# A change to a kernel

A Trainium2 kernel in Tile. Each change is traced through the code before it is run; then its result is given, and at the end why.

## The inputs

From the reference program:

~~~python
D_MODEL = 1024
BATCH = 1
SEQ = 1024
DEPTH = 2
N_META = 16
NORM_EPS = 1e-6
SSM_D_INNER = 2 * D_MODEL
SSM_HEAD_DIM = 64
SSM_HEADS = SSM_D_INNER // SSM_HEAD_DIM
SSM_GROUPS = 4
SSM_HEADS_PER_GROUP = SSM_HEADS // SSM_GROUPS
SSM_STATE = 128
SSM_CONV = 4
SSM_CHUNK = 256
SSM_CONV_DIM = SSM_D_INNER + 2 * SSM_GROUPS * SSM_STATE
SSM_IN_DIM = SSM_D_INNER + SSM_CONV_DIM + SSM_HEADS
SB_HEAD_DIM = 64
SB_HEADS = D_MODEL // SB_HEAD_DIM
SB_WIDTH = SB_HEADS * SB_HEAD_DIM
SB_Q_BLOCK = 128
D_FF = 256 * ((8 * D_MODEL // 3 + 255) // 256)
FFN_CONV = 3
kernel_name = 'hybrid_ssd_stickbreaking_yoco'
_drawn_inputs = setup_inputs
def setup_inputs(seed: int = 0) -> dict:
    key = jax.random.key(seed)
    ks = jax.random.split(key, 32)
    n_a = DEPTH // 2
    n_b = DEPTH - n_a
    f32 = jnp.float32
    def nrm(k, shape, scale):
        return jax.random.normal(k, shape, f32) * scale
    def gain(k, shape):
        return 1.0 + 0.02 * jax.random.normal(k, shape, f32)
    dt0 = jnp.exp(jax.random.uniform(ks[6], (n_a, SSM_HEADS), f32, np.log(1e-3), np.log(1e-1)))
    dt_bias = dt0 + jnp.log(-jnp.expm1(-dt0))
    return {
        'x': jax.random.normal(ks[0], (BATCH, SEQ, D_MODEL), f32),
        'meta_tokens': nrm(ks[1], (N_META, D_MODEL), 1.0),
        'ssd_norm': gain(ks[2], (n_a, D_MODEL)),
        'ssd_w_in': nrm(ks[3], (n_a, D_MODEL, SSM_IN_DIM), D_MODEL ** -0.5),
        'ssd_conv_w': nrm(ks[4], (n_a, SSM_CONV, SSM_CONV_DIM), SSM_CONV ** -0.5),
        'ssd_conv_b': nrm(ks[5], (n_a, SSM_CONV_DIM), 0.02),
        'ssd_dt_bias': dt_bias,
        'ssd_a_log': jnp.log(jax.random.uniform(ks[7], (n_a, SSM_HEADS), f32, 1.0, 16.0)),
        'ssd_d_skip': jax.random.uniform(ks[8], (n_a, SSM_HEADS), f32, 0.5, 1.5),
        'ssd_gate_norm': gain(ks[9], (n_a, SSM_D_INNER)),
        'ssd_w_out': nrm(ks[10], (n_a, SSM_D_INNER, D_MODEL), SSM_D_INNER ** -0.5),
        'kv_norm': gain(ks[11], (D_MODEL,)),
        'w_kv': nrm(ks[12], (D_MODEL, 2 * SB_WIDTH), D_MODEL ** -0.5),
        'sb_norm': gain(ks[13], (n_b, D_MODEL)),
        'sb_w_q': nrm(ks[14], (n_b, D_MODEL, SB_WIDTH), D_MODEL ** -0.5),
        'sb_w_o': nrm(ks[15], (n_b, SB_WIDTH, D_MODEL), SB_WIDTH ** -0.5),
        'ffn_norm': gain(ks[16], (DEPTH, D_MODEL)),
        'ffn_w_up': nrm(ks[17], (DEPTH, D_MODEL, 2 * D_FF), D_MODEL ** -0.5),
        'ffn_conv_w': nrm(ks[18], (DEPTH, FFN_CONV, 2 * D_FF), FFN_CONV ** -0.5),
        'ffn_conv_b': nrm(ks[19], (DEPTH, 2 * D_FF), 0.02),
        'ffn_w_down': nrm(ks[20], (DEPTH, D_FF, D_MODEL), D_FF ** -0.5),
        'final_norm': gain(ks[21], (D_MODEL,)),
    }
def setup_inputs(seed=0):
    import zlib
    import numpy as np
    out = dict(_drawn_inputs(seed))
    spreads = {}
    factors = {'ssd_gate_norm': 3.409,
     'kv_norm': 6.223,
     'sb_norm': 8.0,
     'ffn_norm': 3.678,
     'ffn_conv_b': 3.706,
     'final_norm': 2.754}
    for name, (base, spread) in spreads.items():
        noise = np.random.default_rng([zlib.crc32(name.encode()), seed]).standard_normal(out[name].shape)
        drawn = base * np.exp(spread * noise) if base else spread * noise
        out[name] = jnp.asarray(drawn.astype(out[name].dtype))
    for name, factor in factors.items():
        out[name] = (out[name] * factor).astype(out[name].dtype)
    return out
~~~

## The kernel

This version passes the check below. Parts that the changes do not touch are left out, as marked.

~~~python
from contextlib import ExitStack
from itertools import chain, cycle
import concourse.bass as bass
import concourse.tile as tile
from concourse import mybir
from concourse._compat import with_exitstack
F32 = mybir.dt.float32
F32R = mybir.dt.float32r
AF = mybir.ActivationFunctionType
ALU = mybir.AluOpType
P = 128
D = 1024
KD = D // P
META = 16
SEQ = 1024
L = META + SEQ
EPS = 1e-6
CB = 116
CH = [(c * CB, min(CB, L - c * CB)) for c in range(9)]
TT = [(0, 348), (348, 348), (696, 344)]
# ... lines 21 to 26 left out
HB = 2
FW = 264
ORG = META - HB
# ... lines 30 to 35 left out
KF = FF // P
PAIRS = 8
# ... lines 38 to 40 left out
EARLY = 2
NW = 8
SUMS = ((6, 1), (3, 6), (7, 6), (3, 5), (5, 7)), ((4, 7), (2, 1))
ORD = ((0, 0), (1, 0), (0, 1), (1, 1), (0, 2), (1, 2))
XC = [(c * P, min(P, L - c * P)) for c in range(9)]
XG = [(0, 3 * P), (3 * P, 3 * P), (6 * P, L - 6 * P)]
XB, SQD = 9, (1, 4, 7)
SCALE = 0.125
_PAR = {}
_n = 0
for _name, _w in (
    ("ssd_norm", KD), ("ffn_norm0", KD), ("ffn_norm1", KD), ("kv_norm", KD), ("sb_norm", KD),
    ("gate_norm", 16), ("d_skip", 16), ("ssd_conv_b", 24), ("ssd_conv_w", 24 * 4),
# ... lines 54 to 58 left out
class Trunk:
    def __init__(self, ctx, tc, a):
        self.tc, self.nc, self.a = tc, tc.nc, a
        nc = self.nc
        self.cp = ctx.enter_context(tc.tile_pool(name="cp", bufs=1))
        self.qp = ctx.enter_context(tc.tile_pool(name="qp", bufs=NQ))
        self.tmps = ctx.enter_context(tc.tile_pool(name="up", bufs=8))
        self.wp = ctx.enter_context(tc.tile_pool(name="wp", bufs=3))
        self.sp = ctx.enter_context(tc.tile_pool(name="sp", bufs=SMB, space=bass.MemoryType.PSUM))
# ... lines 68 to 73 stand in the diff
        return f"{s}_{self.n}"
    def Q(self, s, dt=F32):
        return self.qp.tile([P, QW], dt, tag="Q", name=self.nm(s))
    def tmp(self, s):
        return self.tmps.tile([P, TW], F32, tag="U", name=self.nm(s))
    def mm(self, s="mm"):
        return self.lp.tile([P, 512], F32, tag="mm", name=self.nm(s), bufs=2)
    def sm(self, s="sm"):
        return self.sp.tile([P, 512], F32, tag="sm", name=self.nm(s))
    def lg(self, s="lg"):
        return self.lp.tile([P, 512], F32, tag="lg", name=self.nm(s), bufs=LGB)
    def banks(self):
        return self.tc.tile_pool(name=self.nm("lp"), bufs=1, space=bass.MemoryType.PSUM)
    def ex(self, s="ex"):
        return self.sp.tile([P, 512], F32, tag="ex", name=self.nm(s), bufs=1)
    def small(self, s):
        return self.cp.tile([P, 4], F32, tag=s, name=self.nm(s), bufs=4)
    def par(self, name, i=0, w=1):
        o, _ = _PAR[name]
        return self.params[:, o + i : o + i + w]
    def consts(self):
# ... lines 95 to 102 left out
        nc.vector.tensor_tensor(self.fold, self.ident[:, :HEADS], self.ident[:, HEADS : 2 * HEADS], op=ALU.add)
        for i in (2, 3):
            nc.vector.tensor_tensor(self.fold, self.fold, self.ident[:, i * HEADS : (i + 1) * HEADS], op=ALU.add)
# ... lines 106 to 112 left out
        nc.vector.tensor_scalar(self.less_gain, self.par("ffn_norm0", 0, 2 * KD), -1.0, None, op0=ALU.mult)
# ... lines 114 to 122 left out
        w32 = self.wp.tile([P, 1024], F32, tag="w32", name=self.nm("w32"))
# ... lines 124 to 133 left out
    def mm3(self, out, wh, wl, uh, ul, first, last, joins=False):
        mm = self.nc.tensor.matmul
        mm(out, wh, uh, start=first, stop=False, skip_group_check=joins)
        mm(out, wh, ul, start=False, stop=False, skip_group_check=joins)
        mm(out, wl, uh, start=False, stop=last, skip_group_check=joins)
    def split(self, t, s, eng=None):
        nc = self.nc
        hi, lo = self.Q(s + "h", F32R), self.Q(s + "l", F32R)
        for s0, n in TT:
            c = slice(s0, s0 + n)
# ... lines 144 to 152 left out
    def ln_exp(self):
        self.tc.keep_in_program_order(self.nc.scalar.preload_act_table_set("natural_log_exp_and_others"))
    def rstd(self, accs, n, width, y=None, table=True):
        nc = self.nc
        if table:
            self.ln_exp()
        ps = self.sm("ms")
        for i, acc in enumerate(accs):
            nc.tensor.matmul(ps[:, :n], self.ones, acc[:, :n], start=i == 0, stop=i == len(accs) - 1)
        b = accs[0]
        y = self.tmp("y")[:, :n] if y is None else y
        nc.scalar.activation(y, ps[:, :n], AF.Ln, scale=1.0 / width)
        nc.scalar.activation(y, y, AF.Exp, scale=-0.5)
        nc.vector.tensor_tensor(b[:, :n], y, y, op=ALU.mult)
        nc.vector.tensor_tensor(b[:, :n], b[:, :n], ps[:, :n], op=ALU.mult)
        nc.vector.tensor_scalar(b[:, :n], b[:, :n], -0.5 / width, 1.5, op0=ALU.mult, op1=ALU.add)
        nc.vector.tensor_tensor(y, y, b[:, :n], op=ALU.mult)
        return y
    def token_rstd(self, ss, m, k, eps=EPS, y=None):
        nc = self.nc
        b = self.small("tb")
        if y is None:
            y = self.small("ty")
            self.ln_exp()
        nc.vector.tensor_scalar(ss[:m, :k], ss[:m, :k], 1.0 / D, eps, op0=ALU.mult, op1=ALU.add)
        nc.scalar.activation(y[:m, :k], ss[:m, :k], AF.Ln)
        nc.scalar.activation(y[:m, :k], y[:m, :k], AF.Exp, scale=-0.5)
        nc.vector.tensor_tensor(b[:m, :k], y[:m, :k], y[:m, :k], op=ALU.mult)
        nc.vector.tensor_tensor(b[:m, :k], b[:m, :k], ss[:m, :k], op=ALU.mult)
        nc.vector.tensor_scalar(b[:m, :k], b[:m, :k], -0.5, 1.5, op0=ALU.mult, op1=ALU.add)
        nc.vector.tensor_tensor(y[:m, :k], y[:m, :k], b[:m, :k], op=ALU.mult)
        return y
    def square_sum(self, rows, n, width):
        nc = self.nc
        acc = None
        for i, t in enumerate(rows):
            q = self.tmp("sq")
            nc.scalar.activation(q[:, :n], t, AF.Square)
            if acc is None:
                acc = q
            elif i == 1:
                nc.vector.scalar_tensor_tensor(acc[:, :n], acc[:, :n], EPS * width / P, q[:, :n], op0=ALU.add, op1=ALU.add)
            else:
                nc.vector.tensor_tensor(acc[:, :n], acc[:, :n], q[:, :n], op=ALU.add)
        return [acc]
    def norm(self, h, j, u):
        s0, n = TT[j]
        if u is None:
            u = [(self.Q("uh", F32R), self.Q("ul", F32R)) for _ in range(KD)] + [self.rp.tile([P, QW], F32, tag="r", name=self.nm("r"))]
        rows = [h[k][:, s0 : s0 + n] for k in range(KD)]
        for k in range(KD):
            self.parts(rows[k], u[k], s0, n, None, self.nc.vector)
        sums = self.square_sum(rows, n, D)
        factor = lambda: self.rstd(sums, n, D, u[KD][:, HALO + s0 : HALO + s0 + n], j == 0)
# ... lines 207 to 211 left out
    def scaled_project(self, w, u, j, q=None, bank=None):
        s0, n = TT[j]
        ps = self.project(w, u, j, 0, bank=bank)
        q = self.tmp("q") if q is None else q
        self.nc.vector.tensor_tensor(q[:, :n], ps[:, :n], u[KD][:, HALO + s0 : HALO + s0 + n], op=ALU.mult)
        return q
    def parts(self, t, u, s0, n, g, eng=None):
        nc = self.nc
        h, l = (x[:, HALO + s0 : HALO + s0 + n] for x in u)
# ... lines 221 to 223 left out
        else:
            nc.scalar.activation(h, t, AF.Copy, scale=g)
            nc.vector.scalar_tensor_tensor(l, t, g, h.bitcast(F32), op0=ALU.mult, op1=ALU.subtract)
    def project(self, w, u, j, halo, m=P, kb=KD, bank=None):
        s0, n = TT[j]
        ps = (bank or self.mm)("pj")
        o, e = HALO + s0 - halo, HALO + s0 + n
# ... lines 231 to 234 left out
    def conv(self, ps, out, n, taps, halo, wcol, bcol, between=lambda: None, last=None):
        nc = self.nc
        o = halo - taps + 1
        nc.scalar.activation(out, ps[:, o : o + n], AF.Identity, scale=wcol(0), bias=bcol)
        between()
        for i in range(1, taps):
            to = out if last is None or i + 1 < taps else last
            nc.vector.scalar_tensor_tensor(to, ps[:, o + i : o + i + n], wcol(i), out, op0=ALU.mult, op1=ALU.add)
    def load_x(self, pool, mx):
# ... lines 244 to 247 left out
        wdt = self.wp.tile([P, 1024], F32, tag="w32", name="wdt")
        self.ln_exp()
        d = self.dp.tile([KD, P, L], F32, tag="h0_d", name="h0_d")
        r9 = mx.tile([P, 3, 3], F32, tag="r9", name="r9")
        rx = mx.tile([P, 9], F32, tag="rx", name="rx")
        dt = []
        xs = []
        for c, (t0, n) in enumerate(XC):
# ... lines 256 to 261 left out
            if c == 0:
                nc.sync.dma_start(wdt[:, : KD * H], a["w_dt"])
                v = wdt[:, : KD * H].rearrange("p (k h) -> p k h", k=KD)
                nc.gpsimd.tensor_tensor(v, v, self.par("ssd_norm", 0, KD).unsqueeze(2).to_broadcast([P, KD, H]), op=ALU.mult)
            xs.append(xt)
        u = [(self.Q("uh", F32R), self.Q("ul", F32R)) for _ in range(KD)]
        for t in (t for hl in u for t in hl):
            nc.gpsimd.tensor_copy(t[:, :HALO], self.zero)
        hs = [self.Q("h") for _ in range(KD)]
# ... lines 271 to 276 left out
        def stream(j):
            g0, gn = XG[j]
            s0, nn = TT[j]
# ... lines 280 to 286 left out
            for k in range(KD):
                pt = turned(self.lg, j, k)
# ... lines 289 to 293 left out
                if k == 0:
                    ps = self.ex("dtr")
                if k % 4 == 3:
                    for i in range(4):
                        w = (k - 3 + i) * H
                        nc.tensor.matmul(ps[i * H : i * H + H, :nn], wdt[:, w : w + H], hs[k - 3 + i][:, s0 : s0 + nn], start=k == 3, stop=k == KD - 1)
                if j == 2:
                    nc.sync.dma_start(d[k], hs[k][:, :L])
            rows = self.tmp("rows")
            if j == 2:
                nc.gpsimd.memset(rows[:, nn : 3 * CB], 0.0)
            nc.scalar.activation(rows[:, :nn], ps[:, :nn], AF.Copy)
            dt.append(rows)
            self.token_rstd(ss[:, 3 * j : 3 * j + 3], P, 3, y=rx[:, 3 * j : 3 * j + 3])
        def scaled(j):
# ... lines 309 to 311 left out
            for k in range(KD):
                self.parts(turned(self.sm, j, k), u[k], *XG[j], self.par("ssd_norm", k))
        for step, j in ORD:
            (scaled if step else stream)(j)
        rd = self.dp.tile([9, P], F32, tag="r_d", name="r_d")
        nc.sync.dma_start(rd.rearrange("c p -> p c"), rx)
        flat = rd.rearrange("c p -> (c p)")
# ... lines 319 to 329 stand in the diff
    def fetch(self, src, s, t=None, front=0):
        t = self.Q(s) if t is None else t
        self.nc.sync.dma_start(t[:, front : front + L], src)
        if front:
            self.nc.gpsimd.tensor_copy(t[:, :front], self.zero[:, :front])
        return t
    def accumulate(self, h, f, o, n, w, ks, off=0, bank=None):
        ps = (bank or (self.ex if f % 3 == 2 else self.mm))("acc")
        c, o = slice(o - off, o - off + n), slice(o, o + n)
        for i, (hi, lo) in enumerate(ks):
            wh, wl = w(i, f)
            self.mm3(ps[:, :n], wh, wl, hi[:, c], lo[:, c], i == 0, i == len(ks) - 1)
        self.nc.vector.tensor_tensor(h[f][:, o], h[f][:, o], ps[:, :n], op=ALU.add)
    def dt_path(self, parts, r9, cp):
# ... lines 344 to 352 left out
        for j, t in enumerate(parts):
            for i in range(3):
                nc.tensor.matmul(pv[:CB, i * G + j * H : i * G + j * H + H], t[:, i * CB : i * CB + CB], self.fold, start=True, stop=True, skip_group_check=True)
        rows = parts[0]
# ... lines 357 to 359 left out
        e, q, s, v = (self.tmp("dt")[R] for _ in range(4))
        tt, stt, ts = nc.vector.tensor_tensor, nc.vector.scalar_tensor_tensor, nc.vector.tensor_scalar
# ... lines 362 to 364 left out
        tt(v3, v3, bias, op=ALU.add)
        nc.scalar.activation(e, v, AF.Abs)
        nc.scalar.activation(e, e, AF.Exp, scale=-1.0)
        yield 1
        ts(q, e, 0.5, 1.0, op0=ALU.mult, op1=ALU.add)
        nc.vector.reciprocal(q, q)
        tt(s, e, q, op=ALU.mult)
        tt(e, s, s, op=ALU.mult)
        ts(q, e, 1.0 / (13 * 4**6), None, op0=ALU.mult)
        yield 1
        for c in (5, 4, 3, 2, 1):
            stt(q, q, 1.0 / ((2 * c + 1) * 4**c), e, op0=ALU.add, op1=ALU.mult)
        yield 1
        stt(q, q, 1.0, s, op0=ALU.add, op1=ALU.mult)
        stt(dt, v, 0.0, q, op0=ALU.max, op1=ALU.add)
# ... lines 380 to 383 left out
        pa, pe = self.sm("acs"), self.sm("end")
# ... lines 385 to 389 left out
        tt(dte, pe[R], acs, op=ALU.subtract)
        nc.scalar.activation(dte, dte, AF.Exp)
        yield 2
        self.acs_d = self.dp.tile([9, H, CB], F32, tag="acs_d", name="acs_d")
        self.ea_d = self.dp.tile([9, H, CB], F32, tag="ea_d", name="ea_d")
        pr = self.sm("rows")
# ... lines 396 to 398 left out
        nc.vector.tensor_copy(rows[:G, : 3 * CB], pr[:G, : 3 * CB])
        nc.scalar.activation(ea[:G, : 3 * CB], pr[:G, : 3 * CB], AF.Exp)
        for j in range(3):
            for d, t in ((self.acs_d, rows), (self.ea_d, ea)):
# ... lines 403 to 405 left out
    def in_block(self, u, col, cv, out):
        nc = self.nc
        def tile(w, j):
            s0, n = TT[j]
            ps = self.project(w, u, j, HALO, bank=self.ex if j == 2 else None)
            t = out[0][:, s0 : s0 + n]
            self.conv(ps, t, n, 4, HALO, lambda i: self.par("ssd_conv_w", cv * 4 + i), self.par("ssd_conv_b", cv), self.settle)
            self.open.append(lambda: nc.scalar.activation(t, t, AF.Silu))
        return self.a["w_in"][col // P], tile
    def in_group(self, u, g, out):
        def block(col, cv):
            row = []
            src, tile = self.in_block(u, col, cv, row)
            def first(w, j):
                if j == 0:
                    row.append(self.Q("xbc"))
                    out.append(row[0])
# ... lines 423 to 426 left out
    def gate_group(self, u, g, x, acc, later):
        nc = self.nc
        tt = nc.vector.tensor_tensor
        def block(q):
            def tile(w, j):
                s0, n = TT[j]
                ps = self.project(w, u, j, 0, bank=self.ex if j == 2 else None)
                z = self.tmp("z")
                nc.scalar.activation(z[:, :n], ps[:, :n], AF.Silu)
                self.settle()
                later(j, lambda: product(j, z))
            def product(j, z):
                s0, n = TT[j]
                xq = x[q][:, s0 : s0 + n]
                tt(xq, xq, z[:, :n], op=ALU.mult)
                self.open.append(lambda: square(j, z))
            def square(j, z):
                s0, n = TT[j]
                nc.scalar.activation(z[:, :n], x[q][:, s0 : s0 + n], AF.Square)
                if q == 0:
                    acc[j] = z
                elif q == 1:
                    nc.vector.scalar_tensor_tensor(acc[j][:, :n], acc[j][:, :n], EPS * (DI // GROUPS) / P, z[:, :n], op0=ALU.add, op1=ALU.add)
                else:
# ... lines 451 to 457 stand in the diff
        v, r = acc.pop(j)[:, :n], self.tmp("y")[:, :n]
# ... lines 459 to 474 stand in the diff
            f()
    def stream(self, blocks, w0=None):
        calls = {}
        todo = []
        for src, f in blocks:
            if src is None:
                for j in range(3):
                    calls[3 * len(todo) + 1 + j] = lambda f=f, j=j: f(j)
            else:
                todo.append((src, f))
        w = [w0 or self.load_w(todo[0][0], D)]
        for n in range(3 * len(todo)):
            i, j = divmod(n, 3)
            if j == 0:
                if i + 1 < len(todo):
                    w.append(self.load_w(todo[i + 1][0], D))
                cur = w.pop(0)
# ... lines 492 to 500 stand in the diff
        h0 = GH * g
        t0, n = CH[c]
        cc = 3 * (c % 3) + c // 3
        dk = pool.tile([P, 1024], F32, tag="D", name=self.nm("D"))
        dk = dk[:n, : GH * CB].rearrange("p (h l) -> p h l", h=GH)
        nc.sync.dma_start(dk, self.acs_d[c, h0 : h0 + GH].unsqueeze(0).to_broadcast([n, GH, CB]))
# ... lines 507 to 509 left out
            ce = pool.tile([P, GH * CB], F32, tag="E", name=self.nm("E"), bufs=2)
# ... lines 511 to 514 left out
        for i in range(GH):
            nc.scalar.activation(dk[:, i], dk[:, i], AF.Relu, scale=-1.0, bias=self.cols[:n, 1, cc, h0 + i : h0 + i + 1])
        nc.scalar.activation(dk, dk, AF.Exp, scale=-1.0)
# ... lines 518 to 521 left out
    def ssd_front(self, g, x, bt, ct, c, dk, pool):
        nc = self.nc
        h0 = GH * g
        tt = nc.vector.tensor_tensor
# ... lines 526 to 530 left out
        px = self.lg("px")
# ... lines 532 to 548 left out
    def ssd_back(self, g, x, c, dk, ce, xdt, xde, bk, state, pool):
# ... lines 550 to 555 left out
        if c < 8:
            ps = self.lg("S")
# ... lines 558 to 562 left out
            else:
                nc.vector.tensor_tensor(new, state, self.cd[:, cc, h0 : h0 + GH].unsqueeze(2).to_broadcast([P, GH, 64]), op=ALU.mult)
                nc.vector.tensor_tensor(new, new, psv, op=ALU.add)
        py = self.sm("y")
# ... lines 567 to 571 left out
                nc.tensor.matmul(y, state[:, i, :], ce[:, i, :], start=False, stop=True)
        for q in range(4):
            nc.vector.scalar_tensor_tensor(x[q][:, t0:e], x[q][:, t0:e], self.par("d_skip", 4 * g + q),
                                           py[:, q * CB : q * CB + n], op0=ALU.mult, op1=ALU.add)
        return new
    def mixer(self, mx):
        with self.tc.tile_pool(name="start", bufs=3) as pool:
# ... lines 579 to 584 stand in the diff
            def later(j, f):
                if 3 * j + 2 < len(done):
                    f()
# ... lines 588 to 598 stand in the diff
                if n in (2, 3, 4, 5, 6, 7):
                    next(dt, None)
                if n == 14:
                    w0 = self.load_w(blocks[0][0], D)
            work = self.stream(blocks, w0)
            E = mybir.EngineType
            with self.tc.manual_schedule(engines={E.PE, E.DVE, E.Activation, E.Pool}):
                ahead = self.ssd_decays(0, rows[0][5], 0, pool)
                dk, ce = next(ahead)
                for _ in range(EARLY):
                    next(work)
                for g in range(GROUPS):
                    *x, bt, ct = rows[g]
                    tiles, given = (18 - EARLY, 30, 30, 18)[g], 0
                    state = None
                    for c in range(9):
                        for _ in ahead:
                            pass
                        ops = self.ssd_front(g, x, bt, ct, c, dk, pool)
                        now = dk, ce
                        for _ in range((tiles * (c + 1) + 8) // 9 - given):
                            next(work)
                            if given == (tiles * c + 8) // 9:
                                nxt = (g, ct, c + 1) if c < 8 else (g + 1, rows[g + 1][5], 0) if g < 3 else None
                                ahead = self.ssd_decays(*nxt, pool) if nxt else iter([(None, None)])
                                dk, ce = next(ahead)
                            else:
                                next(ahead, None)
                            given += 1
                        state = self.ssd_back(g, x, c, *now, *ops, state, pool)
                        if g == 3:
                            done.append(c)
                            todo, waiting[:] = waiting[:], []
                            for w in todo:
# ... lines 633 to 652 stand in the diff
    def last_weights(self, src, pool):
        out = []
        for i in range(KD // 2):
            w32 = self.wp.tile([P, 1024], F32, tag="w32", name=self.nm("w32"))
            self.nc.sync.dma_start(w32.rearrange("p (r c) -> p r c", r=4), src[:, :, 2 * P * i : 2 * P * (i + 1)].rearrange("r p c -> p r c"))
            if i == 2:
# ... lines 659 to 666 left out
    def enter_ffn(self, layer, h, last, w0, pool):
        nc, F = self.nc, FNS[layer]
        r = self.rp.tile([P, QW], F32, tag="r", name=self.nm("r"))
        edges = [0] + [HB + F * j for j in range(1, 5)]
        if layer == 0:
            edges[0] = HB
            nc.gpsimd.tensor_copy(r[:, :HB], self.zero[:, :HB])
        tiles = [(x, y - x) for x, y in zip(edges, edges[1:])]
        d = self.dp.tile([KD, P, 4 * F], F32, tag=f"hm{layer}", name=f"hm{layer}")
        banks = cycle((self.mm, self.lg, self.ex, self.mm, self.lg))
        ms = {}
        def quarter(j, work=iter(()), pulls=()):
            ws, ops, off = last[j // 2]
            i0 = 4 - len(ops)
            o, n = tiles[j]
            ms[j] = self.sm("ms")
            group = (KD, 2, 1, 1)[j]
            for f in range(KD):
                self.accumulate(h, f, o, n, lambda i, f: tuple(w[:, i0 + i] for w in ws[f]), ops, off, next(banks))
                q = self.tmp("sq")[:, :n]
                nc.scalar.activation(q, h[f][:, o : o + n], AF.Square)
                if f % group:
                    nc.vector.tensor_tensor(total, total, q, op=ALU.add)
# ... lines 690 to 693 left out
                for _ in range(pulls[f] if pulls else 0):
                    next(work, None)
            factors(j)
            store(j)
        def factors(j):
            o, n = tiles[j]
            c = r[:, o : o + n]
            b, ps = self.tmp("y")[:, :n], ms.pop(j)[:, :n]
            if j == 0:
                self.ln_exp()
            nc.scalar.activation(c, ps, AF.Ln, scale=1.0 / D, bias=self.eps)
            nc.scalar.activation(c, c, AF.Exp, scale=-0.5)
            nc.scalar.activation(b, c, AF.Square, scale=(0.5 / D) ** 0.5)
            stt = nc.vector.scalar_tensor_tensor
            stt(b, ps, EPS * D, b, op0=ALU.add, op1=ALU.mult)
            stt(c, b, 1.5, c, op0=ALU.subtract, op1=ALU.mult)
        def rest():
            forms.append(form_tiles())
            yield from self.forms(h, r, 1, layer, forms[1][1:], pool)
        def form_tiles():
            wide = [(self.Q("bh", F32R), self.Q("bl", F32R)) for _ in range(KD // 4)]
            for x in wide[1]:
                nc.gpsimd.memset(x.bitcast(F32)[:, HB + 2 * F : 2 * FW], 0.0)
            own = {i: (self.Q("bh", F32R), self.Q("bl", F32R)) for i in (0, 2, 3, 4, 6)}
            out = {i: [tuple(x[:, k * FW : k * FW + HB + F] for x in own[i]) for k in range(KD // 2)] for i in own}
            both = [tuple(x[:, k % 2 * 2 * FW : k % 2 * 2 * FW + HB + 2 * F] for x in wide[k // 2]) for k in range(KD // 2)]
            out[1] = [tuple(x[:, : HB + F] for x in hl) for hl in both]
            out[5] = [tuple(x[:, F :] for x in hl) for hl in both]
            return out, out, both
        def store(j):
            for k in range(KD):
                nc.sync.dma_start(d[k, :, F * j : F * (j + 1)], h[k][:, HB + F * j : HB + F * (j + 1)])
        forms = [form_tiles()]
        w0 = self.up_weights(layer, 0, pool, w0)
        quarter(0)
        work = chain(self.forms(h, r, 0, layer, forms[0][1:], pool), self.scaled_tile(h, r, 2, layer))
        for j, pulls in ((1, (0, 0, 1, 1, 1, 1, 1, 1)), (2, (1, 1, 2, 2, 1, 2, 1, 2)), (3, (2,) * KD)):
            quarter(j, work, pulls)
        for _ in work:
            pass
        return d, w0, forms, rest()
    def scaled_tile(self, h, r, j, layer):
        F = FNS[layer]
        c = slice(F * j + HB * (j > 0), F * (j + 1) + HB)
# ... lines 738 to 742 left out
    def forms(self, h, r, t, layer, tiles, pool):
        nc, F = self.nc, FNS[layer]
        N, N2 = HB + F, HB + 2 * F
        tt = nc.vector.tensor_tensor
        out, both = tiles
# ... lines 748 to 758 left out
        t1, t2, t3, t4 = ({} for _ in range(4))
        if t == 0:
            scaled = self.scaled_tile(h, r, 0, layer)
            for k in half:
                next(scaled)
                parts(out[0][k], b11[k])
                yield
            for k in half:
                next(scaled)
# ... lines 768 to 774 left out
        for k in half:
            next(scaled)
            t1[k] = less(b12[k], b11[k])
            yield
        for k in half:
            next(scaled)
# ... lines 781 to 804 left out
    def up_raw(self, layer, b):
        out = [self.wp.tile([P, 1024], F32, tag="w32", name=self.nm("w32")) for _ in range(2)]
# ... lines 807 to 809 left out
    def up_sums(self, b, g, v, pool):
        H = D // 2
        tt = (self.nc.vector if b < 2 else self.nc.gpsimd).tensor_tensor
        x, y = (pool.tile([P, QW], F32, tag="x32", name=self.nm("x32"), bufs=2) for _ in range(2))
        tt(x[:, :H], v[:, :H], v[:, H:], op=ALU.add)
# ... lines 815 to 826 left out
    def up(self, layer, w0, forms, rest, pool):
        nc, F = self.nc, FNS[layer]
        tt = nc.vector.tensor_tensor
        N = HB + F
        cw, cb = f"ffn_conv_w{layer}", f"ffn_conv_b{layer}"
        d = self.dp.tile([KF, P, 4 * F], F32, tag=f"g{layer}", name=f"g{layer}")
        def block(b, t, w):
            def product(i, ps, start=True):
                wh, wl, c0 = w[i]
                for k in range(KD // 2):
                    c = slice(c0 + k * P, c0 + k * P + P)
                    self.mm3(ps[:, :N], wh[:, c], wl[:, c], *forms[t][0][i][k], start and k == 0, k == KD // 2 - 1, not start)
                return ps
            def conv(x, i, back=False):
                o = self.tmp("c")[:, :F]
                back = x[:, :F] if back else None
                self.conv(x, o, F, 3, HB, lambda q: self.par(cw, (KF * i + b) * 3 + q), self.par(cb, KF * i + b), last=back if i else None)
# ... lines 844 to 853 left out
            add = lambda o, x, y: tt(o[:, :N], x[:, :N], y[:, :N], op=ALU.add)
# ... lines 855 to 889 left out
    def down(self, layer, gd, hd, pool, after):
# ... lines 891 to 893 left out
        tt = nc.vector.tensor_tensor
# ... lines 895 to 962 left out
        acc = {}
# ... lines 964 to 968 left out
        def add(i, f, t, ps, first):
# ... lines 970 to 975 left out
        rows = range(2 * NW, KF)
        ws, us = [], {}
        def weights(b, hi, lo):
            w32 = self.wp.tile([P, 1024], F32, tag="w32", name=self.nm("w32"))
# ... lines 980 to 1003 left out
        for m in range(0, len(plan), 2):
            r, i, _ = plan[m]
# ... lines 1006 to 1032 left out
        banks = cycle((self.mm, self.mm, self.ex, self.lg, self.lg))
# ... lines 1034 to 1048 left out
    def heads(self, u, p, pool):
        nc, a = self.nc, self.a
        class Pair:
# ... lines 1052 to 1056 left out
                w32 = self.wp.tile([P, 1024], F32, tag="w32", name=self.nm("w32"))
# ... lines 1058 to 1075 left out
            def half(me, kind, j, h):
                s0, n = TT[j]
                if h == 0:
                    me.ps[kind, j] = self.pj.tile([P, 512], F32, tag="mm", name=self.nm("pj"), bufs=2)
# ... lines 1080 to 1096 left out
            def key(me, j, t):
                s0, n = TT[j]
# ... lines 1099 to 1109 left out
                    t = self.Q("qs", F32R) if j else pool.tile([P, 2 * TW], F32R, tag="qs", name=self.nm("qs"), bufs=2)
# ... lines 1111 to 1134 left out
        for j, (s0, _) in enumerate(TT):
# ... lines 1136 to 1143 left out
    def weigh(self, i, jj, qd, ks, prev, pool, ps):
# ... lines 1145 to 1147 left out
        s0 = TT[jj][0]
# ... lines 1149 to 1152 left out
        for a in range(2):
            for x, part in enumerate(qd[a]):
                nc.tensor.matmul(ps[:nt, a, :m], part[:, c0 : c0 + nt], ks[a][:, s0 : s0 + m], start=x == 0, stop=x == 1)
        for t, r in ((kp, self.rt[2]), (bt, self.rt[1])):
            nc.scalar.activation(t[:nt, :, :m], ps[:nt, :, :m], AF.Sigmoid, scale=r[:nt, i : i + 1])
# ... lines 1158 to 1168 left out
    def turn(self, i, jj, bt, wt):
# ... lines 1170 to 1172 left out
        for a in range(2):
            pt = self.sm("wT")
            for x, c in enumerate(blocks):
# ... lines 1176 to 1181 left out
    def values(self, p, chunks, v, os, od):
        nc = self.nc
        po = self.ex("po")
        for b, (i, wt) in enumerate(chunks):
            nt = CH[i][1]
            w = slice(b * CB, b * CB + nt)
            for x, c in enumerate(c for jj in range(i // 3, -1, -1) for c in range(3 * jj, min(3 * jj + 3, i + 1))):
                for a in range(2):
                    nc.tensor.matmul(po[64 * a : 64 * a + 64, w], v[: CH[c][1], c, 64 * a : 64 * a + 64], wt[a][: CH[c][1], c, :nt],
                                     start=x == 0, stop=x == i, skip_group_check=True)
        for b, (i, _) in enumerate(chunks):
            j, c0 = i // 3, (i % 3) * CB
            t0, nt = CH[i]
            if c0 == 0:
                os[p] = self.tmp("o")
            nc.scalar.activation(os[p][:, c0 : c0 + nt], po[:, b * CB : b * CB + nt], AF.Copy)
            if i % 3 == 2:
                nc.scalar.dma_start(od[p, :, TT[j][0] : t0 + nt], os[p][:, : TT[j][1]])
    def attention(self, u, pool):
        od = self.dp.tile([PAIRS, P, L], F32, tag="o_d", name="o_d")
# ... lines 1202 to 1208 left out
        both = lambda p: p.tile([P, 2, 512], F32, tag="lg2", name=self.nm("lg"))
        mine, spare = ExitStack(), ExitStack()
        self.pj = mine.enter_context(self.banks())
        def flush(n):
            if ready and (ready[-1][1] % 2 or ready[-1][1] == 8):
                p = ready[0][0]
                self.values(p, [(i, wts.pop((p, i))) for _, i in ready], pairs[p].v, os, od)
                ready.clear()
            if len(turns) > n:
                p, i, jj, bt = turns.pop(0)
                if jj == i // 3:
                    wts[p, i] = [self.Q("wt")[:, : 9 * CB].rearrange("p (c t) -> p c t", t=CB) for _ in range(2)]
                self.turn(i, jj, bt, wts[p, i])
                if jj == 0:
                    ready.append((p, i))
# ... lines 1224 to 1234 left out
        for p in range(PAIRS):
            prev = None
            for n, (i, jj) in enumerate(steps):
# ... lines 1238 to 1240 left out
                if p + 1 == PAIRS and n == 9:
                    mine.close()
                    more = spare.enter_context(self.banks())
                ps = both(more if p + 1 == PAIRS and n > 8 and n % 2 else self.lp)
                bt = self.weigh(i, jj, now[0].qd[i // 3], now[0].ks, prev, pool, ps)
                todo, late = late, []
# ... lines 1247 to 1252 left out
                for f in todo + chores[:1]:
# ... lines 1254 to 1259 left out
                turns.append((p, i, jj, bt))
# ... lines 1261 to 1264 left out
    def o_proj(self, hd, od, pool):
# ... lines 1266 to 1269 left out
        spans = (ORG, META + 2 * F), (META + 2 * F, L)
# ... lines 1271 to 1275 left out
        ops = [[x[:, ORG:L] for x in self.split(self.fetch(od[p], "o"), "o")] for p in range(first - 2)]
        ops = [ops + [part(p, 0) for p in (first - 2, first - 1)], ops]
        for f in range(KD):
            w = self.load_w(a["w_o_f"][f], first * P)
            h[f] = self.Q("h")
            self.nc.sync.dma_start(h[f][:, : L - ORG], hd[f, :, ORG:])
            if f == 4:
                w0 = self.up_sums(0, *self.up_raw(1, 0), pool)
            for j in range(4):
                o, e = (HB + F * j) * (j > 0), HB + F * (j + 1)
                self.accumulate(h, f, o, e - o, lambda i, f: (w[0][:, i * P : i * P + P], w[1][:, i * P : i * P + P]), ops[j // 2])
        ops = [part(p, 0) for p in range(first, PAIRS)], [part(p, 1) for p in range(first - 2, PAIRS)]
        ws = self.last_weights(a["w_o"][4:], pool)
        return self.enter_ffn(1, h, [(ws, ops[0], 0), (ws, ops[1], HB + 2 * F)], w0, pool)
# ... lines 1290 to 1292 left out
    def finish_tile(self, h, j):
        nc, out = self.nc, self.a["out"]
        if j == 0:
            self.gfin = self.wp.tile([P, D], F32, tag="w32", name="gfin")
            nc.sync.dma_start(self.gfin, self.a["final_norm"].to_broadcast([P, D]))
        n = FNS[1]
        s0, last = n * j, j == 3
        chunks = [(i, s0 + P * i) for i in range(n // P)]
        ss = self.small("fs")
        banks = cycle((self.lg, self.mm) if last else (self.sm,))
        def flip(t0, b):
            p = next(banks)("fin")
# ... lines 1305 to 1307 left out
        if not last:
            accs = self.square_sum([h[k][:, s0 : s0 + n] for k in range(KD)], n, D)
            pss = self.sm("fs")
            for i, _ in chunks:
                for x, acc in enumerate(accs):
                    nc.tensor.matmul(pss[:, i : i + 1], acc[:, i * P : i * P + P], self.one, start=x == 0, stop=x + 1 == len(accs))
# ... lines 1314 to 1316 left out
        else:
            s2 = self.cp.tile([P, 2, 2], F32, tag="fs2", name="fs2")
            flipped = {(i, b): flip(t0, b) for i, t0 in chunks for b in range(2)}
            for i, _ in chunks:
# ... lines 1321 to 1329 left out
            nc.vector.tensor_tensor(ss[:, :2], s2[:, 0], s2[:, 1], op=ALU.add)
# ... lines 1331 to 1337 left out
                    p = flip(t0, b)
                nc.vector.scalar_tensor_tensor(y[:, w], p, r[:, i : i + 1], self.gfin[:, w], op0=ALU.mult, op1=ALU.mult)
                if last:
                    nc.sync.dma_start(out[t0 : t0 + P, w], y[:, w])
            if not last:
                nc.sync.dma_start(out[t0 : t0 + P, :], y)
    def run(self, ctx):
# ... lines 1345 to 1354 stand in the diff
                    u = self.norm(h, j, u)
                    self.spill_tile(h, h1, *TT[j])
                    return u
                u = self.down(0, g, d, pool, to_attention)
        with tc.tile_pool(name="att", bufs=2) as pool, self.banks() as self.lp:
            E = mybir.EngineType
            with tc.manual_schedule(engines={E.PE, E.DVE, E.Activation, E.Pool}):
                od = self.attention(u, pool)
        with tc.tile_pool(name="ff1", bufs=2) as pool, self.banks() as self.lp:
            d, *forms = self.o_proj(h1, od, pool)
            g = self.up(1, *forms, pool)
# ... lines 1366 to 1416 left out
~~~

## The check

Each version is built for the chip and then run in the instruction-level simulator with its race detector on. The run must end, and the outputs must be finite and agree with the reference within bounds. A version can fail by a data race, a semaphore race, a deadlock, NaN or inf, wrong values, a read of memory that it has not written, or a refusal by the build. The simulator fills memory that was never written with NaN and refuses most reads of bytes that still belong to an earlier tile. Tile gives a tile its slot at its first write; tiles of one tag take their slots in the order in which the code first writes them, while other ready work may be reordered; a deadlock over slots is found when the kernel is built.

## Change 1, to the kernel above

~~~diff
--- before.py
+++ after.py
@@ -68,6 +68,7 @@
         self.dp = ctx.enter_context(tc.tile_pool(name="dp", bufs=1, space=bass.MemoryType.DRAM))
         self.n = 0
         self.open = []
+        self.spread = []
         self.consts()
     def nm(self, s):
         self.n += 1
@@ -319,11 +320,6 @@
         for j in range(3):
             nc.sync.dma_start(r9[:CB, :, j], flat[3 * CB * j : 3 * CB * (j + 1)].rearrange("(i p) -> p i", p=CB))
         return d, u, dt, r9
-    def spill(self, rows, name):
-        d = self.dp.tile([len(rows), P, L], F32, tag=name, name=name)
-        for k, t in enumerate(rows):
-            self.nc.gpsimd.dma_start(d[k], t[:, :L])
-        return d
     def spill_tile(self, rows, d, s0, n):
         for k, t in enumerate(rows):
             self.nc.sync.dma_start(d[k, :, s0 : s0 + n], t[:, s0 : s0 + n])
@@ -451,7 +447,7 @@
                     tt(acc[j][:, :n], acc[j][:, :n], z[:, :n], op=ALU.add)
             return self.a["w_in"][4 * g + q], tile
         return [block(q) for q in range(4)]
-    def gate_norm(self, g, x, acc, j):
+    def gate_norm(self, g, x, acc, j, table=True):
         s0, n = TT[j]
         nc, width = self.nc, DI // GROUPS
         tt = nc.vector.tensor_tensor
@@ -459,16 +455,19 @@
         ps = (self.mm if j else self.ex)("ms")[:, :n]
         nc.tensor.matmul(ps, self.ones, v, start=True, stop=True)
         nc.scalar.activation(v, ps, AF.Copy)
-        self.ln_exp()
+        if table:
+            self.ln_exp()
         nc.scalar.activation(r, v, AF.Ln, scale=1.0 / width)
         nc.scalar.activation(r, r, AF.Exp, scale=-0.5)
-        for _ in range(2):
-            tt(v, v, r, op=ALU.mult)
-        nc.vector.tensor_scalar(v, v, -0.5 / width, 1.5, op0=ALU.mult, op1=ALU.add)
-        tt(r, r, v, op=ALU.mult)
-        for q in range(4):
+        def refine():
+            for _ in range(2):
+                tt(v, v, r, op=ALU.mult)
+            nc.vector.tensor_scalar(v, v, -0.5 / width, 1.5, op0=ALU.mult, op1=ALU.add)
+            tt(r, r, v, op=ALU.mult)
+        def scale(q):
             xq = x[q][:, s0 : s0 + n]
             nc.vector.scalar_tensor_tensor(xq, xq, self.par("gate_norm", 4 * g + q), r, op0=ALU.mult, op1=ALU.mult)
+        return refine, scale
     def settle(self):
         todo, self.open = self.open, []
         for f in todo:
@@ -492,9 +491,11 @@
             if n in calls:
                 calls.pop(n)()
             todo[i][1](cur, j)
+            if self.spread:
+                self.spread.pop(0)()
             yield
         self.settle()
-        for f in calls.values():
+        for f in chain(self.spread, calls.values()):
             f()
     def ssd_decays(self, g, ct, c, pool):
         nc = self.nc
@@ -579,6 +580,7 @@
             hd, u, *dt = self.load_x(pool, mx)
             dt = self.dt_path(*dt, mx)
         with self.tc.tile_pool(name="ssd", bufs=3) as pool:
+            nc = self.nc
             yd, rows = [None] * 4, [[] for _ in range(4)]
             accs = [{} for _ in range(4)]
             done, waiting = [], []
@@ -588,11 +590,30 @@
                 else:
                     waiting.append((j, f))
             def gate(g):
+                scales = []
+                def spill(q):
+                    if q == 0:
+                        yd[g] = self.dp.tile([4, P, L], F32, tag=f"y{g}_d", name=f"y{g}_d")
+                    for f in scales:
+                        f(q)
+                    nc.gpsimd.dma_start(yd[g][q], rows[g][q][:, :L])
                 def norm(j):
-                    self.gate_norm(g, rows[g], accs[g], j)
-                    if j == 2 and g < 2:
-                        yd[g] = self.spill(rows[g][:4], f"y{g}_d")
-                return self.gate_group(u, g, rows[g], accs[g], later if g == 3 else lambda j, f: f()) + [(None, norm)]
+                    refine, scale = self.gate_norm(g, rows[g], accs[g], j)
+                    if g < 2:
+                        self.spread.append(refine)
+                        scales.append(scale)
+                        if j == 2:
+                            self.spread += [lambda q=q: spill(q) for q in range(4)]
+                    else:
+                        refine()
+                        todo = [lambda q=q: [scale(q), scale(q + 1)] for q in (0, 2)]
+                        if j == 2:
+                            self.spread += todo
+                        else:
+                            for f in todo:
+                                f()
+                tiles = self.gate_group(u, g, rows[g], accs[g], later if g == 3 else lambda j, f: f())
+                return tiles + [(None, norm)] if g < 3 else tiles
             into = lambda g: self.in_group(u, g, rows[g])
             blocks = into(1) + gate(0) + into(2) + gate(1) + into(3) + gate(2) + gate(3)
             for n, _ in enumerate(self.stream(into(0))):
@@ -633,20 +654,29 @@
                                 later(*w)
                 for _ in work:
                     pass
-        return hd, [r[:4] for r in rows], yd
-    def out_proj(self, hd, ys, yd, pool):
+        def end():
+            for j in range(3):
+                refine, scale = self.gate_norm(3, rows[3], accs[3], j, j == 0)
+                refine()
+                for q in range(4):
+                    scale(q)
+        return hd, [r[:4] for r in rows], yd, end
+    def out_proj(self, hd, ys, yd, end, pool):
         a = self.a
         h = [None] * KD
-        for g in range(3):
+        banks = cycle((self.mm, self.lg, self.ex, self.mm, self.lg))
+        for i, g in enumerate((2, 0, 1)):
             ops = [self.split(ys[g][q] if yd[g] is None else self.fetch(yd[g][q], "y"), "y") for q in range(4)]
             for f in range(KD):
                 w = self.load_w(a["w_out_f"][g, f], 4 * P)
-                if g == 0:
+                if i == 0:
                     h[f] = self.fetch(hd[f], "h", front=HB)
-                if g == 2 and f == 2:
+                if i == 0 and f == 2:
+                    end()
+                if i == 2 and f == 2:
                     w0 = self.up_sums(0, *self.up_raw(0, 0), pool)
                 for s0, n in TT:
-                    self.accumulate(h, f, HB + s0, n, lambda i, f: (w[0][:, i * P : i * P + P], w[1][:, i * P : i * P + P]), ops, HB)
+                    self.accumulate(h, f, HB + s0, n, lambda i, f: (w[0][:, i * P : i * P + P], w[1][:, i * P : i * P + P]), ops, HB, None if i else next(banks))
         ops = [[self.split_half(ys[3][q][:, L // 2 * x : L // 2 * (x + 1)], "y") for q in range(4)] for x in range(2)]
         ws = self.last_weights(a["w_out"][12:], pool)
         return self.enter_ffn(0, h, [(ws, o, HB + L // 2 * x) for x, o in enumerate(ops)], w0, pool)
@@ -1345,10 +1375,10 @@
         tc = self.tc
         with self.banks() as self.lp:
             with tc.tile_pool(name="mx", bufs=1) as mx:
-                hd, ys, yd = self.mixer(mx)
+                hd, ys, yd, end = self.mixer(mx)
             self.rp = ctx.enter_context(tc.tile_pool(name="rp", bufs=1))
             with tc.tile_pool(name="ff0", bufs=2) as pool:
-                d, *forms = self.out_proj(hd, ys, yd, pool)
+                d, *forms = self.out_proj(hd, ys, yd, end, pool)
                 g = self.up(0, *forms, pool)
                 h1 = self.dp.tile([KD, P, L], F32, tag="h1_d", name="h1_d")
                 def to_attention(h, j, u):
~~~

### Trace

1. The hunks in diff order.
 - `__init__`: adds the list `self.spread`.
 - `spill` leaves the class.
 - `gate_norm`: gains `table`, and returns `refine` and `scale` instead of running them. It touches `v` and `r` (tag U, 8 slots), and PSUM `ex`/`mm`.
 - `stream`: pops one `spread` entry after each tile and runs the remainder at the end.
 - `mixer`: a local `nc`, a new `gate` with a local `spill(q)`, and no norm entry for group 3. A new `end()` is returned.
 - `out_proj`: group order 2, 0, 1, `end()` at `i == 0 and f == 2`, and PSUM tags rotated for the first group.
 - `run`: passes `end` through.

2. Tile numbers in `stream`. Each `in_group` has six blocks (four x, then bt and ct), so 18 tiles; each gate has four blocks, so 12. The list gives into(1) 0-17, gate(0) 18-29, into(2) 30-47, gate(1) 48-59, into(3) 60-77, gate(2) 78-89, gate(3) 90-101. The consumer takes 2 + 16 + 30 + 30 + 18 = 96 tiles, and `for _ in work` takes the last six. That agrees with the 102 tiles.

3. Are the norm calls still placed after their sums? `calls[3 * len(todo) + 1 + j]` gives 31, 32, 33 for group 0. The last product of gate(0) is in tile 29. Its square waits in `self.open` and is run by the `self.settle` passed to `conv` in tile 30. The sums are therefore complete before `norm(0)` at 31. Group 1 uses 61-63 and group 2 uses 91-93, where tile 90's `self.settle()` serves the same purpose. All keys are below 102, so none is lost.

4. Spread for groups 0 and 1. At 31 `refine` of j=0 is appended and popped after the tile; at 32 the same for j=1. At 33 `refine` of j=2 and four spills are appended; `refine` runs at 33 and the spills at 34, 35, 36, 37. Every `scales` entry therefore has its `refine` executed earlier. Closures: `lambda q=q` binds q, and each `norm` call owns its own `refine` and `scale`. `yd[g]` is made at q=0, before any use.

5. Arithmetic of `refine`: v·r·r, then the affine, then r times that, as in the removed lines. `v` stays alive through the closure after `acc.pop(j)`, and no other writer of `v` comes between. Before each DMA `spill(q)` runs `scale(q)` for all three TT ranges, 0-1039, which covers `[:, :L]`. The bytes sent to DRAM are all written and scaled.

6. Does the later release of `rows[0]` starve tag Q and close a cycle under `manual_schedule`? Previously all four x rows were spilled at 33, ahead of tile 33's new Q. Now tile 33 first-writes `rows[2][1]` while all four are still held. Live then: u 16, rows[0] x 4, rows[1] 6, rows[2] 2, total 28. `rows[0]`'s bt and ct are finished, since group 0's nine chunks end before tile 18. `NQ` is left out, but a lower bound can be formed from the passing order.

7. In group 0 tile 15 first-writes `rows[1][5]`. Counts of given tiles: by the end of c=6 `(16*7+8)//9` = 13, by the end of c=7 15. Tile 15 is given index 13, so it falls at c=7. Chunk 8's front still needs `rows[0]`'s bt, and its decays receive ct, so six of rows[0], six of rows[1] and 16 of u are live: 28 tiles. `manual_schedule` fixes that order on each engine and it builds, so NQ is likely at least 28. The new need at 33 is exactly 28. At tile 36 two x rows have had their spills issued: 16 + 2 + 6 + 3 = 27. At 39 it is 16 + 0 + 6 + 4 = 26. Group 1 repeats this at 63: 16 + 4 + 6 + 2 = 28. The printed order leaves no slot cycle.

8. Tag U, eight slots. For groups 0 and 1 three `r` live to 37; each `v` goes after its `refine`. The printed lines of in_block take no `tmp`, so the peak is 3 `v` plus 1 `r` at 31, then at most 4. The omitted lines of the ssd routines could take one, but their printed SBUF buffers come from `pool`.

9. Tag U around group 2. At 91-92 refine and scales run at once. At 93 r2 stays while z90, z91, z92 and z93 exist: five. Its two `todo` entries run at 93 and 94. Here z90 and z91 become `accs[3][0]` and `[1]`, and z92 waits on `later(2, ...)`. Tile 90 is given index 12, chunk 6, with `done` at length 6; j=0 and j=1 pass `3*j+2 < 6`, and j=2 waits for chunk 8. z95 also waits. The total stays within eight, and the waiting products run on `done.append(8)`, which needs none of these slots.

10. Group 3. `gate(3)` now lists no norm. After tile 101 the generator's `self.settle()` runs the last squares, so `accs[3]` has all three keys with four terms each and the EPS term added at q=1. Does anything in `end()` outlive its memory? It reads `rows[3]` (Q), `accs[3]` (U), `self.ones`, `self.par` and PSUM from `self.mm`/`self.ex`; none of these comes from `ssd` or `mx`, which are closed by then. `self.lp` is still the same open pool.

11. Does `ys[3]` get scaled before use? `end()` is called at i=0, f=2; `split_half(ys[3]...)` is traced after all three groups, and Tile orders it by the read-after-write on the Q tile. Group 2's scales finished at tile 94, before its `split`. Three `v` and up to three `r` fit the eight U slots.

12. `table=j == 0`: only the preload call is skipped for j=1 and 2. The Trainium skill (ScalarE: Activation LUTs) says a missing function gives wrong results without fault, but that the back end puts a load before each activation that needs one. Here Copy is filler in every set, Ln and Exp share the preloaded set, and the last Silu precedes `end()` inside the manual region. Besides Ln and Exp, the printed ACT operations between are Copy.

13. `out_proj` order. `h[f]` is fetched at `i == 0`, before its first accumulate; group 2 has `yd[2]` None, so it is split directly. Groups 0 and 1 fetch `yd` DRAM tiles written by the spill DMAs, a tracked dependency. `up_sums` moves with `i == 2`, still the last group, and `w0` is set once. The lambda's own `i` shadows the loop's, so indexing of `w` is unchanged, and `w_out_f[g, f]` still uses the group. Q need falls in the first group: 4 + 4 + 8 + 8 = 24, with no fetched copy.

14. PSUM: `next(banks)` gives `mm`, `lg`, `ex`, `mm`, `lg`, existing tags of [P, 512] fp32, one 2 KiB bank each, n at most 348. `end()` takes `ex` then `mm` twice; each tile is read out by an ACT Copy, so it frees without later work. The PSUM page warns of engines meeting in a bank; separate live tiles have separate banks, and Tile orders accesses in one.

15. Pool queue: the spill DMA is issued from gpsimd and waits on DVE scales earlier in program order. The later Q writer waits on the DMA; DVE never waits on anything later. The removed `self.spill` had its printed caller in `gate`, now the local function; an omitted caller cannot be excluded.

16. Weighing. No certain fault was found. The riskiest new access is tile 33's first write of `rows[2][1]` with all four old x rows still held. The tile-15 first write under `if j == 0: row.append(self.Q("xbc"))` likely already needs 28 slots, which would close it. A small remainder stays in omitted lines. The forecast is that the version passes.

Verdict before the run: it passes the check (chance of passing: 88 in 100).

### Result

The version passed the check. It also gave the right result on a Trainium2 chip.

## Why change 1 passed

A near version deadlocked:

~~~text
DeadlockException: Deadlock detected!
Tile xbc_428_3200 (needed by I-3226, InstActivation from kernel.py::239) is waiting for a slot of tag 'Q' of pool 'qp' (bufs=28); all of that tag's slots are held by uh_11_133, uh_13_135, uh_15_137, uh_17_139, uh_19_141, uh_21_143, uh_23_145, uh_25_147, ul_12_134, ul_14_136, ul_16_138, ul_18_140, ul_20_142, ul_22_144, ul_24_146, ul_26_148, xbc_107_551, xbc_119_670, xbc_126_780, xbc_137_902, xbc_159_1198, xbc_175_1325, xbc_204_1525, xbc_225_1684, xbc_256_1897, xbc_285_2106, xbc_384_2863, xbc_409_3037.
[cut]
~~~

From that version to this one (the hunks that bear on the fault; 5 others are left out):

~~~diff
--- before.py
+++ after.py
@@ -469,9 +465,8 @@
             nc.vector.tensor_scalar(v, v, -0.5 / width, 1.5, op0=ALU.mult, op1=ALU.add)
             tt(r, r, v, op=ALU.mult)
-        def scale(qs):
-            for q in qs:
-                xq = x[q][:, s0 : s0 + n]
-                nc.vector.scalar_tensor_tensor(xq, xq, self.par("gate_norm", 4 * g + q), r, op0=ALU.mult, op1=ALU.mult)
-        return [refine, lambda: scale((0, 1)), lambda: scale((2, 3))]
+        def scale(q):
+            xq = x[q][:, s0 : s0 + n]
+            nc.vector.scalar_tensor_tensor(xq, xq, self.par("gate_norm", 4 * g + q), r, op0=ALU.mult, op1=ALU.mult)
+        return refine, scale
     def settle(self):
         todo, self.open = self.open, []
@@ -595,10 +591,26 @@
                     waiting.append((j, f))
             def gate(g):
-                def spill():
-                    yd[g] = self.spill(rows[g][:4], f"y{g}_d")
+                scales = []
+                def spill(q):
+                    if q == 0:
+                        yd[g] = self.dp.tile([4, P, L], F32, tag=f"y{g}_d", name=f"y{g}_d")
+                    for f in scales:
+                        f(q)
+                    nc.gpsimd.dma_start(yd[g][q], rows[g][q][:, :L])
                 def norm(j):
-                    self.spread += self.gate_norm(g, rows[g], accs[g], j)
-                    if j == 2 and g < 2:
-                        self.spread.append(spill)
+                    refine, scale = self.gate_norm(g, rows[g], accs[g], j)
+                    if g < 2:
+                        self.spread.append(refine)
+                        scales.append(scale)
+                        if j == 2:
+                            self.spread += [lambda q=q: spill(q) for q in range(4)]
+                    else:
+                        refine()
+                        todo = [lambda q=q: [scale(q), scale(q + 1)] for q in (0, 2)]
+                        if j == 2:
+                            self.spread += todo
+                        else:
+                            for f in todo:
+                                f()
                 tiles = self.gate_group(u, g, rows[g], accs[g], later if g == 3 else lambda j, f: f())
                 return tiles + [(None, norm)] if g < 3 else tiles
~~~

The pass holds because the group 0 and 1 x rows leave tag `Q` soon enough. The deciding rule, from the code and message: when all slots of the tag are held, a new `Q` tile gets its slot only once an earlier tile is released, and under `manual_schedule` the work that releases it must not stand, in an engine's written order, behind work that needs the new tile. The message gives `bufs=28`.

At tile 33, 16 `u` tiles, four old x rows, six of the next group and two new rows make exactly 28. Tile 36 writes a third new row, so one old row must already be spilled. In this version `refine` is popped after tiles 31, 32 and 33, and `self.spread += [lambda q=q: spill(q) for q in range(4)]` yields row spills after tiles 34 to 37. Two rows are sent before tile 36.

The near version queued three entries per `norm` through `self.spread += self.gate_norm(...)`, plus one `spill` for all four rows: ten entries, popped after tiles 31 to 40. The message fits: 16 `uh`/`ul` and 12 `xbc` hold the 28 slots, and `xbc_428_3200` waits. By count, the 12 are likely the four unspilled rows, six of the next group and two new rows, and the waiter the third, at tile 36. The first release it could use stood after tile 40.

The trace in hindsight. The deciding work is in steps 4, 6 and 7: the pops after 31 to 37, 28 tiles at 33, 27 at 36 and 26 at 39. Recounted, these agree, and `bufs=28` in the message confirms the bound of step 7, which was inferred because `NQ` is left out. Step 16 names tile 33, which fills the tag; tile 36 is where the near version broke, and step 7 had already counted it. Steps 8 and 15 rested on omitted lines. The result settles the doubts over `U` slots, the Pool-queue order and an omitted caller of the removed `spill` for this build.

To carry over. When work that releases pool slots is spread over later loop trips under a fixed schedule, list the pop trip of each entry and check that enough releases precede each new first write of that tag.
